# A change to a kernel

A Trainium2 kernel in raw Bass. Each change is traced through the code before it is run; then its result is given, and at the end why.

## The inputs

From the reference program:

~~~python
D_MODEL = 2048
BATCH = 1
SEQ = 256
DEPTH = 2
GRID_W = 64
CTX_LEN = 256
N_MIXERS = 2
MIXER_MLA = 0
MIXER_FOURIER = 1
N_MLA_LAYERS = (DEPTH + 1) // 2
N_FNO_LAYERS = DEPTH // 2
N_HEADS = 16
Q_LORA = 512
KV_LORA = 512
QK_NOPE = 128
QK_ROPE = 64
V_DIM = 128
ROPE_BASE = 10000.0
Q_BLOCK = 128
SM_SCALE = (QK_NOPE + QK_ROPE) ** -0.5
FNO_GROUPS = 8
FNO_GROUP_DIM = D_MODEL // FNO_GROUPS
D_FF = 5632
CONV_W = 3
NORM_EPS = 1e-6
N_MOD = 6
kernel_name = "hybrid_mla_fnet_convffn_dit"
_drawn_inputs = setup_inputs
def setup_inputs(seed: int = 0) -> dict:
    key = jax.random.key(seed)
    ks = jax.random.split(key, 20)
    nrm = jax.random.normal
    f32 = jnp.float32
    D = D_MODEL
    return {
        "x": nrm(ks[0], (BATCH, SEQ, D), f32),
        "c": nrm(ks[1], (BATCH, D), f32),
        "ctx": nrm(ks[2], (BATCH, CTX_LEN, D), f32),
        "c_ctx": nrm(ks[3], (D,), f32),
        "ada_w": nrm(ks[4], (DEPTH, D, N_MOD * D), f32) * D ** -0.5,
        "ada_b": nrm(ks[5], (DEPTH, N_MOD * D), f32) * 0.02,
        "norm1_g": 1.0 + 0.02 * nrm(ks[6], (DEPTH, D), f32),
        "norm2_g": 1.0 + 0.02 * nrm(ks[7], (DEPTH, D), f32),
        "mla_w_dqkv": nrm(ks[8], (N_MLA_LAYERS, D, Q_LORA + KV_LORA + QK_ROPE), f32) * D ** -0.5,
        "mla_q_norm_g": 1.0 + 0.02 * nrm(ks[9], (N_MLA_LAYERS, Q_LORA), f32),
        "mla_kv_norm_g": 1.0 + 0.02 * nrm(ks[10], (N_MLA_LAYERS, KV_LORA), f32),
        "mla_w_uq": nrm(ks[11], (N_MLA_LAYERS, Q_LORA, N_HEADS * (QK_NOPE + QK_ROPE)), f32) * Q_LORA ** -0.5,
        "mla_w_ukv": nrm(ks[12], (N_MLA_LAYERS, KV_LORA, N_HEADS * (QK_NOPE + V_DIM)), f32) * KV_LORA ** -0.5,
        "mla_w_o": nrm(ks[13], (N_MLA_LAYERS, N_HEADS * V_DIM, D), f32) * (N_HEADS * V_DIM) ** -0.5,
        "fno_w": nrm(ks[14], (N_FNO_LAYERS, D, D), f32) * D ** -0.5,
        "ffn_w_up": nrm(ks[15], (DEPTH, D, 2 * D_FF), f32) * D ** -0.5,
        "ffn_conv_w": nrm(ks[16], (DEPTH, CONV_W, 2 * D_FF), f32) * CONV_W ** -0.5,
        "ffn_conv_b": nrm(ks[17], (DEPTH, 2 * D_FF), f32) * 0.02,
        "ffn_w_down": nrm(ks[18], (DEPTH, D_FF, D), f32) * D_FF ** -0.5,
        "final_norm_g": 1.0 + 0.02 * nrm(ks[19], (D,), f32),
    }
def setup_inputs(seed=0):
    import zlib
    import numpy as np
    out = dict(_drawn_inputs(seed))
    spreads = {}
    factors = {'norm1_g': 6.941,
     'norm2_g': 2.841,
     'mla_q_norm_g': 8.0,
     'mla_kv_norm_g': 8.0,
     'ffn_conv_b': 3.589,
     'final_norm_g': 2.922}
    for name, (base, spread) in spreads.items():
        noise = np.random.default_rng([zlib.crc32(name.encode()), seed]).standard_normal(out[name].shape)
        drawn = base * np.exp(spread * noise) if base else spread * noise
        out[name] = __import__('jax').numpy.asarray(drawn.astype(out[name].dtype))
    for name, factor in factors.items():
        out[name] = (out[name] * factor).astype(out[name].dtype)
    return out
~~~

## The kernel

This version passes the check below. Parts that the changes do not touch are left out, as marked.

~~~python
from contextlib import ExitStack
import numpy as np
import concourse.bass as bass
from concourse import mybir
P = 128
D = 2048
KT = D // P
SEQ = 256
NTOK = 2 * SEQ
HEADS = 16
LORA = 512
LT = LORA // P
ROPE = 64
VD = 128
SM_SCALE = (128 + ROPE) ** -0.5
EPS = 1e-6
D_FF = 5632
FT = D_FF // P
PARTS = (32, 12)
UNIT = P
CH = 8 * UNIT
# ... lines 22 to 27 stand in the diff
TABLE_C = 2 * FREQS + 6
TABLE_S, TABLE_MS = TABLE_C + SEQ, TABLE_C + 2 * SEQ
DFT = TABLE_C + 3 * SEQ + 8
QUARTERS = 4
QK = KT // QUARTERS
MODS_EARLY = 2 * QUARTERS
N_EARLY = QUARTERS * KT
C_KR = 4 * QUARTERS
C_HEAD = C_KR + 2
N_HEAD = 2 * HEADS
C_WO = C_HEAD + N_HEAD
C_FFN0 = C_WO + 2 * KT
N_FFN = FT * 4 + FT * KT // 8
C_FNO = C_FFN0 + N_FFN
C_FFN1 = C_FNO + 2 * KT
N_CHUNKS = C_FFN1 + N_FFN
SH1, SC1, G1, SH2, SC2, G2 = range(6)
ADA_BLOCKS = [(G1, 1), (SC2, 1), (SH2, 1), (G2, 2), (6 + SC1, 2), (6 + SH2, 1), (6 + SC2, 1), (6 + G2, 1)]
B_DQKV, B_HEADS, B_WO, B_UP0, B_DOWN0, B_PART0, B_FNO, B_UP1 = range(8)
ADA_AT = [0]
for _first, _n in ADA_BLOCKS:
    ADA_AT.append(ADA_AT[-1] + KT * _n)
N_ADA = ADA_AT[-1]
def backbone(nc, xT, ctxT, cond, ada_late, ada_b, gains, lat_gains, early_w, weights, conv, consts, rope,
             dft, outT):
    f32, f32r = mybir.dt.float32, mybir.dt.float32r
    ALU, ACT, AX = mybir.AluOpType, mybir.ActivationFunctionType, mybir.AxisListType
    es = ExitStack()
    with es:
# ... lines 57 to 60 left out
        def at(name, shape, dtype, offset):
            return nc.alloc_sbuf_tensor_at(name, shape, dtype, offset=base + offset)
        def place(name, shape, dtype=f32):
            offset = cursor[0]
            cursor[0] += -(-4 * int(np.prod(shape[1:])) // 32) * 32
            assert cursor[0] <= room - 64, (name, cursor[0], room)
            return at(name, shape, dtype, offset)
# ... lines 68 to 71 left out
        h_pre = at("h_pre", [P, KT, SEQ], f32, h_at)
# ... lines 73 to 75 left out
        ada = place("ada", [P, ARING, D])
# ... lines 77 to 79 left out
        acc0 = place("acc0", [P, D])
# ... lines 81 to 85 left out
        cq_sq = at("cq_sq", [P, LT, SEQ], f32, rs_at + 4 * NTOK)
# ... lines 87 to 109 left out
        ckv = at("ckv", [P, LT, NTOK], f32, o)
        cq_hi = place("cq_hi", [P, LT, SEQ], f32r)
        o = cursor[0]
        cq_lo = place("cq_lo", [P, LT, SEQ], f32r)
        cq = at("cq", [P, LT, SEQ], f32, o)
        kr_hi = place("kr_hi", [P, 2, NTOK], f32r)
        kr_mix = place("kr_mix", [P, 2, NTOK], f32r)
        heads_at = cursor[0]
        qn_hi = place("qn_hi", [P, 2, SEQ], f32r)
        qn_lo = place("qn_lo", [P, 2, SEQ], f32r)
        kn_hi = place("kn_hi", [P, 2, NTOK], f32r)
        kn_lo = place("kn_lo", [P, 2, NTOK], f32r)
        v_hi = place("v_hi", [P, 2, 4, 2 * VD], f32r)
        v_lo = place("v_lo", [P, 2, 4, 2 * VD], f32r)
        qr_hi = place("qr_hi", [P, 2, SEQ], f32r)
        qr_mix = place("qr_mix", [P, 2, 2, SEQ], f32r)
        pt_at = cursor[0]
        pt_hi = place("pt_hi", [P, 4, SEQ], f32r)
        pt_lo = place("pt_lo", [P, 4, SEQ], f32r)
        rope_s = place("rope_s", [P, 2 * SEQ + P + 4])
        cos, sin, rot = rope_s[:, 0:SEQ], rope_s[:, SEQ:2 * SEQ], rope_s[:, 2 * SEQ:2 * SEQ + P]
        pairing = rope_s[:, 2 * SEQ + P:]
        early_rows = at("early_rows", [P, 2, 512], f32, phase_at)
        kv_sq = at("kv_sq", [P, LT, NTOK], f32, phase_at)
        early = [at("early0", [P, RING, CH], f32, ada_at), at("early1", [P, RING, CH], f32, phase_at + 4096)]
        silu_z = at("silu_z", [P, KT, 32], f32, sqt_at)
        hc_hi = at("hc_hi", [P, KT, SEQ], f32r, heads_at)
# ... lines 137 to 142 stand in the diff
        prob = at("prob", [P, 2, NTOK], f32, rs_at)
        qraw = at("qraw", [P, SEQ], f32, sqt_at)
        tq = at("tq", [P, SEQ], f32, sqt_at + 4 * SEQ)
        cursor[0] = phase_at
        a_hi = place("a_hi", [P, PARTS[0], SEQ], f32r)
        a_lo = place("a_lo", [P, PARTS[0], SEQ], f32r)
        cv = place("cv", [P, 2, 2, SEQ])
        ga = at("ga", [P, SEQ], f32, rs_at + 12 * SEQ)
        acc1 = place("acc1", [P, D])
        cursor[0] = phase_at
        cursor[0] += 64
        ab_hi = place("ab_hi", [P, 2, 2, AB], f32r)
        ab_lo = place("ab_lo", [P, 2, 2, AB], f32r)
        assert cursor[0] <= phase_at + 4 * PARTS[1] * SEQ
        cursor[0] = phase_at + 4 * PARTS[1] * SEQ
        dft_hi = place("dft_hi", [P, 2, DFT], f32r)
        o = cursor[0]
        dft_lo = place("dft_lo", [P, 2, DFT], f32r)
        dft_s = at("dft_s", [P, 2, DFT], f32, o)
        assert cursor[0] <= phase_at + 4 * PARTS[0] * SEQ
        cursor[0] = phase_at + 4 * PARTS[0] * SEQ
        f_hi = place("f_hi", [P, KT, SEQ], f32r)
        f_lo = place("f_lo", [P, KT, SEQ], f32r)
        bank = [es.enter_context(nc.psum_tensor(f"bank{i}", [P, 512], f32)) for i in range(8)]
# ... lines 167 to 172 stand in the diff
            sem(n) for n in ("cond_in", "const_in", "small_in", "conv_in", "dft_in"))
        stored = sem("stored")
        hi_done, lo_done, chunk_used = sem("hi_done"), sem("lo_done"), sem("chunk_used")
        silu_c_done, silu_zero, silu_ready, ada_used, early_used = (
            sem("silu_c_done"), sem("silu_zero"), sem("silu_ready"), sem("ada_used"), sem("early_used"))
        rows_out, rows_turned = sem("rows_out"), sem("rows_turned")
        ada_rows, ada_turned = sem("ada_rows"), sem("ada_turned")
        acc_cleared, ada_summed, mod_done, scl_done = (
            sem("acc_cleared"), sem("ada_summed"), sem("mod_done"), sem("scl_done"))
        sq_done, sqt_done, norm_summed, var_done, std_done, rstd_done = (
            sem(n) for n in ("sq_done", "sqt_done", "norm_summed", "var_done", "std_done", "rstd_done"))
        sq0_done, lat_sq, lat_done, xr_done = sem("sq0_done"), sem("lat_sq"), sem("lat_done"), sem("xr_done")
        eps_set = sem("eps_set")
        pre_done, h_hi_done, h_ready = sem("pre_done"), sem("h_hi_done"), sem("h_ready")
        lat_pre, lat_hi, lat_ready = sem("lat_pre"), sem("lat_hi"), sem("lat_ready")
        kr_taken, kr_rot, kr_step, kr_hi_done, kr_ready, kr_zero = (
            sem("kr_taken"), sem("kr_rot"), sem("kr_step"), sem("kr_hi_done"), sem("kr_ready"), sem("kr_zero"))
        tile_done, tile_taken, y_done, y_free = sem("tile_done"), sem("tile_taken"), sem("y_done"), sem("y_free")
        v_done, v_hi_done, v_taken, kn_done, kn_hi_done, kn_taken, q0_done, qn_hi_done, qn_taken = (
            sem(n) for n in ("v_done", "v_hi_done", "v_taken", "kn_done", "kn_hi_done", "kn_taken", "q0_done", "qn_hi_done",
                             "qn_taken"))
        rq_taken, cos_done, rot_done, sin_done, rope_done, qr_hi_done, qr_moved, qr_ready = (
            sem(n) for n in ("rq_taken", "cos_done", "rot_done", "sin_done", "rope_done", "qr_hi_done",
                             "qr_moved", "qr_ready"))
        s_done, negmax_done, exp_done, rinv_done, prob_done = (
            sem(n) for n in ("s_done", "negmax_done", "exp_done", "rinv_done", "prob_done"))
        t_done, pt_hi_done, pt_ready, o_done, o_hi_done, o_taken = (
            sem(n) for n in ("t_done", "pt_hi_done", "pt_ready", "o_done", "o_hi_done", "o_taken"))
        wide_done, mid_done, left_done, silu_done, gated, a_hi_done, a_ready = (
            sem(n) for n in ("wide_done", "mid_done", "left_done", "silu_done", "gated", "a_hi_done", "a_ready"))
        dft_hi_done, dft_ready, ab_done, ab_hi_done, ab_ready, f_hi_done = (
            sem(n) for n in ("dft_hi_done", "dft_ready", "ab_done", "ab_hi_done", "ab_ready", "f_hi_done"))
        T_UP0, T_DFT = 4, 4 + 2 * FT
        T_UP1 = T_DFT + KT
        Y_WO, Y_FFN0 = 0, KT
        Y_FNO, Y_FFN1 = Y_FFN0 + 2 * KT, Y_FFN0 + 3 * KT
        NRM_KV, NRM_Q, NRM_L0F, NRM_L1, NRM_L1F, NRM_OUT = 2, 3, 4, 5, 6, 7
        H_L0F, H_L1, H_L1F, H_OUT = 32, 48, 64, 80
        SQ_ADDS = KT - 2
        FOURIER_AT = (5, 9, 13)
        WIDE_HI, WIDE_LO = (1, 3, 6, 9, 11, 13), (2, 5, 8, 11, 13, 16)
        PART_ADA = (0, 1, 4, 5)
        SPREAD = ((1, 5), (6, 10), (11, 16))
        MOD_G2 = (MODS_EARLY + 4, MODS_EARLY + 8)
        def one(ap):
            return ap.rearrange("p o n -> p (o n)")
        def row(t, i):
            return one(t[:, bass.ds(i, 1), :])
        def early_slot(a):
            return early[a // RING % 2][:, a % RING, :]
        def cq_bank(t):
# ... lines 224 to 229 stand in the diff
            return head_chunk(2 * j - 2) + 1 if j else C_HEAD
        def rope_chunk(j):
            return head_chunk(2 * j - 1) if j else C_HEAD + 1
        def kq_chunk(m):
            return head_chunk(m - 1) + (m - 1) % 2 if m else C_HEAD + 2
        B_K, B_Q, B_V, B_R = 0, 1, (2, 0), 2
        ROWS_BANK = [7] * len(ADA_BLOCKS)
        ROWS_BANK[B_HEADS] = 5
        block = es.enter_context(nc.Block())
        @block.sync
        def _(sp):
            def load_chunk(c, slot):
                sp.dma_start(raw[:, slot, :], one(weights[bass.ds(c, 1), :, :].rearrange("o p n -> p o n")))\
                    .then_inc(raw_in[slot], 16)
            def load_early(a):
                sp.dma_start(early_slot(a), early_w[a, :, :]).then_inc(early_in[a % EARLY_RING], 16)
            def follow_split(c, slot):
                if isinstance(c, int) and c + RING >= N_CHUNKS:
                    return
                sp.wait_ge(lo_done, c + 1)
                load_chunk(c + RING, slot)
            def follow_ada(a, slot):
                if isinstance(a, int) and a + ARING >= N_ADA:
                    return
                sp.wait_ge(ada_used, a + 1)
                sp.dma_start(ada[:, slot, :], one(ada_late[bass.ds(a + ARING, 1), :, :].rearrange("o p n -> p o n")))\
                    .then_inc(ada_in[slot], 16)
            sp.dma_start(cond_s[:, :, :], cond).then_inc(cond_in, 16)
            sp.dma_start(const_s[:, :, :], consts).then_inc(const_in, 16)
            for r in range(4):
                ks = slice(QK * r, QK * r + QK)
                sp.dma_start(ctx_s[:, ks, :], ctxT[:, ks, :]).then_inc(ctx_in[r], 16)
            for r in range(4):
                ks = slice(QK * r, QK * r + QK)
                sp.dma_start(x[:, ks, :], xT[:, ks, :]).then_inc(x_in[r], 16)
            for a in range(EARLY_RING):
                load_early(a)
            sp.dma_start(gain_s[:, :, :], gains).then_inc(small_in, 16)
            sp.dma_start(lgain_s[:, :, :], lat_gains).then_inc(small_in, 16)
            sp.dma_start(bias_s[:, :, :], ada_b).then_inc(small_in, 16)
            sp.dma_start(rope_s[:, :], rope).then_inc(small_in, 16)
            for a in range(EARLY_RING, N_EARLY):
                sp.wait_ge(early_used, a - EARLY_RING + 1)
                load_early(a)
                g, i = a // KT, a % KT - 12
                if g and i >= 0:
                    follow_split(4 * g + i - RING, i)
                elif i == 3:
                    for c in range(RING):
                        load_chunk(c, c)
            follow_split(C_KR - RING, 0)
            follow_split(C_KR - RING + 1, 1)
# ... lines 282 to 300 stand in the diff
            sp.dma_start(conv_s[:, :, :], conv[0]).then_inc(conv_in, 16)
            def square(c0, b, first=0):
                with sp.Fori(first, KT // 2 - 1) as i:
                    for t in range(2):
                        follow_ada(ADA_AT[b] + 2 * i + t, t)
                        for e in range(2):
                            follow_split(c0 + 4 * i + 2 * t + 4 + e, (c0 + 2 * t + e) % RING)
                for t in range(2):
                    follow_ada(ADA_AT[b] + KT - 2 + t, t)
                for c in range(c0 + 2 * KT, c0 + 2 * KT + 4):
                    follow_split(c, c % RING)
            def ffn(c0, layer):
                def up(c, a, turned=0, extra=False):
                    for s in range(2):
                        if a is not None:
                            follow_ada(a + s, (s + turned) % ARING)
                        for e in range(4):
                            if extra and s and e == 3:
                                follow_ada(a + 2, turned)
                            follow_split(c + 4 * s + 4 + e, (c0 + e) % RING)
                up(c0, None)
                b = B_UP1 if layer else B_UP0
                if layer == 0:
                    for late, (first, last) in enumerate(SPREAD):
                        with sp.Fori(first, last) as i:
                            up(c0 + 8 * i, ADA_AT[b] + 2 * (i - 1) + late, late % 2)
                        if late < 2:
                            up(c0 + 8 * last, ADA_AT[b] + 2 * (last - 1) + late, late, extra=True)
                else:
                    with sp.Fori(1, 8) as i:
                        up(c0 + 8 * i, ADA_AT[b] + 2 * (i - 1))
                    up(c0 + 64, ADA_AT[b] + 14)
                    with sp.Fori(9, 16) as i:
                        up(c0 + 8 * i, None)
                c1 = c0 + 4 * PARTS[0]
                with sp.Fori(0, 8) as i:
                    for t in range(2):
                        if layer == 0:
                            for e in range(2):
                                follow_ada(ADA_AT[B_DOWN0] + 4 * i + 2 * t + e, e)
                        for e in range(4):
                            follow_split(c1 + 8 * i + 4 * t + 4 + e, (c1 + e) % RING)
                c2 = c1 + 2 * PARTS[0]
                with sp.Fori(0, PARTS[1] // 2) as i:
                    up(c2 + 8 * i, ADA_AT[B_PART0] + 2 * i if layer == 0 else None)
                c3 = c2 + 4 * PARTS[1]
                if layer == 0:
                    sp.wait_ge(chunk_used, c2)
                    sp.dma_start(dft_s[:, :, :], dft).then_inc(dft_in, 16)
                for t in range(8):
                    if layer == 0 and t in PART_ADA:
                        a = PART_ADA.index(t)
                        follow_ada(ADA_AT[B_PART0] + 12 + a, a % ARING)
                    for c in range(c3 + 3 * t + 4, c3 + 3 * t + 7):
                        follow_split(c, c % RING)
            follow_ada(ADA_AT[B_WO], 0)
            for c in range(C_WO + 4, C_WO + 8):
                follow_split(c, c % RING)
            follow_ada(ADA_AT[B_WO] + 1, 1)
            square(C_WO, B_WO, first=1)
            ffn(C_FFN0, 0)
            sp.wait_ge(tile_taken, T_DFT)
            sp.dma_start(conv_s[:, :, :], conv[1]).then_inc(conv_in, 16)
            square(C_FNO, B_FNO)
            ffn(C_FFN1, 1)
            for q in range(4):
                sp.wait_ge(pre_done, H_OUT + 4 * (q + 1))
                sp.dma_start(outT[:, 4 * q:4 * q + 4, :], h_pre[:, 4 * q:4 * q + 4, :]).then_inc(stored, 16)
            sp.wait_ge(stored, 64)
        @block.gpsimd
        def _(pool):
            def residual_squares(round_, after):
# ... lines 373 to 376 left out
                for m in range(1, SQ_ADDS):
                    pool.wait_ge(sqt_done, t0 + m + 1)
                    pool.wait_ge(sq_done, a0 + m)
                    pool.tensor_tensor(sq[:, 0:SEQ], sq[:, 0:SEQ], sqt[:, m % 2, :], ALU.add).then_inc(sq_done, 1)
            def clear(b, accs):
                pool.wait_ge(ada_summed, b)
                for acc in accs:
                    pool.memset(acc[:, :], 0.0).then_inc(acc_cleared, 1)
            residual_squares(0, (o_taken, 1 + HEADS))
# ... lines 386 to 391 left out
        def _(act):
            def split(c, rounds):
                slot = rounds % RING
                act.wait_ge(raw_in[slot], 4 * (c - slot) + 16)
                if not (isinstance(c, int) and c < RING):
                    act.wait_ge(chunk_used, c - RING + 1)
                act.copy(w_hi[:, slot, :], raw[:, slot, :]).then_inc(hi_done, 1)
# ... lines 399 to 406 left out
            def row_std(n_sum):
                act.wait_ge(norm_summed, n_sum + 1)
                act.activation(rstd[:, 0:SEQ], bank[6][:, 0:SEQ], ACT.Sqrt, bias=eps[:, 0:1], scale=1.0 / D)\
# ... lines 410 to 448 left out
            def cq_square(t):
                act.wait_ge(chunk_used, C_KR - 2 + 2 * (t // 2))
# ... lines 451 to 454 left out
            split(C_KR, C_KR)
            split(C_KR + 1, C_KR + 1)
            for t in range(LT):
                cq_square(t)
            split(C_HEAD, C_HEAD)
            std(2, NTOK)
            split(C_HEAD + 1, C_HEAD + 1)
# ... lines 462 to 466 left out
            split(C_HEAD + 2, C_HEAD + 2)
            split(C_HEAD + 3, C_HEAD + 3)
# ... lines 469 to 525 left out
            split(C_HEAD + 4, C_HEAD + 4)
            keys_high(0)
            split(C_HEAD + 5, C_HEAD + 5)
            split(C_HEAD + 6, C_HEAD + 6)
            exps(0)
            for n in range(HEADS):
                c, more, j = head_chunk(n), n + 1 < HEADS, n // 2 + 1
                normalised_probs(n)
                if n % 2 and more:
# ... lines 535 to 537 left out
                if n == HEADS // 2:
# ... lines 539 to 541 left out
                if more:
                    keys_high(n + 1)
                if more:
                    queries_high(n + 1)
                if n % 2 and more:
# ... lines 547 to 550 left out
                if n % 2 == 0 and n + 2 < HEADS:
# ... lines 552 to 554 left out
                if more:
# ... lines 556 to 558 left out
            out_high(HEADS - 1)
# ... lines 560 to 652 left out
            square(C_WO, Y_WO, 0, (o_taken, 1 + HEADS))
# ... lines 654 to 673 left out
                if g:
                    back(g - 1)
            def start_fourier(m):
                if m in FOURIER_AT:
                    fourier(FOURIER_AT.index(m))
            normed(5, NRM_L1, H_L1, 6 + SH1, B_PART0, start_fourier)
            for g in range(len(FOURIER_AT), 9):
                fourier(g)
            square(C_FNO, Y_FNO, 2, (norm_summed, NRM_L1 + 1))
            normed(6, NRM_L1F, H_L1F, 6 + SH2, B_FNO, wide_splits(C_FFN1))
            ffn(C_FFN1, T_UP1, FT, Y_FFN1, 1, NRM_L1F + 1)
            row_std(NRM_OUT)
        @block.vector
        def _(dve):
            def split(c, slot):
                dve.wait_ge(hi_done, c + 1)
                dve.tensor_tensor(w_lo[:, slot, :], raw[:, slot, :], w_hi[:, slot, :].bitcast(f32), ALU.subtract)\
                    .then_inc(lo_done, 1)
            def lo_of(dst, src, hi_part, done):
                dve.tensor_tensor(dst, src, hi_part.bitcast(f32), ALU.subtract).then_inc(done, 1)
            def clear_accs(b):
                dve.wait_ge(ada_summed, b)
                n0 = (ADA_AT[b] - ADA_AT[B_UP0]) // KT
                for n, acc in enumerate((acc0, acc1)[:ADA_BLOCKS[b][1]]):
                    dve.memset(acc[:, :], 0.0).then_inc(acc_cleared, 1)
# ... lines 699 to 711 stand in the diff
                dve.wait_ge(ada_turned, b + 1)
                for i in range(n):
                    out, bias = [m[:, first + i, :].rearrange("p (q t) -> p t q", t=4) for m in (mod, bias_s)]
                    op = dve.tensor_tensor(out, bank[7][:, i * KT:(i + 1) * KT].rearrange("p (t q) -> p t q", t=4), bias,
                                           ALU.add)
                op.then_inc(mod_done, 1)
            def scales(i, scale, gain, need):
                dve.wait_ge(mod_done, need)
                dve.scalar_tensor_tensor(scl[:, i, :], scale, 1.0, gain_s[:, gain, :], ALU.add, ALU.mult)\
                    .then_inc(scl_done, 1)
            def invert(k, cols):
                dve.wait_ge(std_done, k)
                dve.reciprocal(rstd[:, 0:cols], rstd[:, 0:cols]).then_inc(rstd_done, 1)
                dve.wait_ge(rstd_done, k)
            dve.memset(eps[:, :], EPS).then_inc(eps_set, 1)
            dve.memset(psum_row[:, :], 0.0).then_inc(y_free, 2)
            dve.memset(negmax[:, :], 0.0).then_inc(o_taken, 1)
            dve.memset(rinv[:, :], 0.0).then_inc(tile_taken, 4)
            dve.memset(silu_z[:, :, :], 0.0).then_inc(silu_zero, 1)
            dve.memset(kr_hi[ROPE:P, 0, :].bitcast(f32), 0.0).then_inc(kr_zero, 1)
            dve.memset(kr_hi[0:ROPE, 1, :].bitcast(f32), 0.0).then_inc(kr_zero, 1)
            def variance(cols, n):
                dve.tensor_scalar(rstd[:, 0:cols], bank[6][:, 0:cols], 1.0 / n, EPS, ALU.mult, ALU.add)\
                    .then_inc(var_done, 1)
            def first_mods(g):
                ks = slice(QK * g, QK * g + QK)
                dve.wait_ge(rows_turned, g + 1)
                first = bank[6][:, 0:2 * 2 * KT].rearrange("p (k m s) -> p m k s", m=2, s=2)
                dve.tensor_tensor(mod_c[:, :, ks], first[:, :, ks, 1], bias_s[:, 0:2, ks], ALU.add).then_inc(mod_done, 1)
                dve.tensor_tensor(mod[:, 0:2, ks], first[:, :, ks, 0], bias_s[:, 0:2, ks], ALU.add).then_inc(mod_done, 1)
                for i, md in ((1, mod_c), (0, mod)):
                    dve.wait_ge(mod_done, 2 * g + 2 - i)
                    dve.scalar_tensor_tensor(scl[:, i, ks], md[:, SC1, ks], 1.0, gain_s[:, 0, ks], ALU.add, ALU.mult)\
                        .then_inc(scl_done, 1)
                dve.wait_ge(scl_done, 2 * g + 2)
            def normalised(g, j):
                k, context = tile_of(g, j)
                dst, src, cols = (ctx_s, ctx_s, slice(0, SEQ)) if context else (h_pre, x, slice(SEQ, NTOK))
                dve.tensor_tensor(dst[:, k, :], src[:, k, :], rstd[:, cols], ALU.mult).then_inc(xr_done, 1)
# ... lines 751 to 755 left out
            def kr_take():
                dve.wait_ge(chunk_used, C_HEAD)
                dve.tensor_copy(kro[:, :], bank[7][:, :]).then_inc(kr_taken, 1)
            def kr_turn():
                dve.wait_ge(kr_rot, 1)
                dve.tensor_tensor(krt[:, :], bank[7][:, 0:SEQ], sin, ALU.mult).then_inc(kr_step, 1)
                dve.tensor_tensor(kro[:, SEQ:NTOK], kro[:, SEQ:NTOK], cos, ALU.mult).then_inc(kr_step, 1)
                dve.wait_ge(kr_step, 2)
                dve.tensor_tensor(kro[:, SEQ:NTOK], kro[:, SEQ:NTOK], krt[:, :], ALU.add).then_inc(kr_step, 1)
# ... lines 765 to 768 left out
                lo_of(kr_mix[ROPE:P, 0, :], kro[ROPE:P, :], kr_hi[ROPE:P, 1, :], kr_ready)
            def kv_normalise():
                invert(2, NTOK)
                dve.wait_ge(norm_summed, NRM_Q + 1)
                dve.tensor_scalar(sq[:, 0:SEQ], bank[6][:, 0:SEQ], 1.0 / LORA, EPS, ALU.mult, ALU.add)\
                    .then_inc(var_done, 1)
                for m in range(LT):
                    dve.scalar_tensor_tensor(ckv[:, m, :], bank[m][:, :], lgain_s[:, 1, m:m + 1], rstd[:, :],
                                             ALU.mult, ALU.mult).then_inc(lat_pre, 1)
            dve.wait_ge(norm_summed, 2)
            variance(NTOK, D)
            invert(1, NTOK)
            for g in range(QUARTERS):
                for j in range(2 * QK):
                    normalised(g, j)
            dve.wait_ge(small_in, 16 * 4)
            split(0, 0)
            for g in range(QUARTERS):
                first_mods(g)
                for j in range(2 * QK):
                    first_lo(g, j)
                    if g == 0 and j == 1:
                        split(1, 1)
                split(4 * g + 2, 2)
                split(4 * g + 3, 3)
# ... lines 794 to 799 stand in the diff
            variance(NTOK, LORA)
            split(C_HEAD, C_HEAD % RING)
            kv_normalise()
            split(C_HEAD + 1, (C_HEAD + 1) % RING)
            for m in range(LT):
                dve.wait_ge(lat_hi, m + 1)
                lo_of(ckv_lo[:, m, :], ckv[:, m, :], ckv_hi[:, m, :], lat_ready)
            dve.wait_ge(std_done, 3)
            dve.reciprocal(sq[:, 0:SEQ], sq[:, 0:SEQ]).then_inc(rstd_done, 1)
            dve.wait_ge(rstd_done, 3)
            for m in range(LT):
                dve.scalar_tensor_tensor(cq[:, m, :], cq_bank(m), lgain_s[:, 0, m:m + 1], sq[:, 0:SEQ],
                                         ALU.mult, ALU.mult).then_inc(lat_pre, 1)
            kr_take()
            for m in range(LT):
                dve.wait_ge(lat_hi, LT + m + 1)
                lo_of(cq_lo[:, m, :], cq[:, m, :], cq_hi[:, m, :], lat_ready)
            def v_low(j, e):
                dve.wait_ge(v_hi_done, 2 * j + e + 1)
                lo_of(v_lo[:, j % 2, 2 * e:2 * e + 2, :], bank[B_V[e]][:, :].rearrange("p (t n) -> p t n", t=2),
                      v_hi[:, j % 2, 2 * e:2 * e + 2, :], v_taken)
            def keys_low(m):
                dve.wait_ge(kn_hi_done, m + 1)
                lo_of(kn_lo[:, m % 2, :], bank[B_K][:, :], kn_hi[:, m % 2, :], kn_taken)
            def queries_low(m):
                dve.wait_ge(qn_hi_done, m + 1)
                dve.scalar_tensor_tensor(qn_lo[:, m % 2, :], bank[B_Q][:, 0:SEQ], SM_SCALE,
                                         qn_hi[:, m % 2, :].bitcast(f32), ALU.mult, ALU.subtract).then_inc(qn_taken, 1)
            def rope_cos(j):
                dve.wait_ge(rq_taken, j + 1)
                dve.scalar_tensor_tensor(tq[:, :], qraw[:, :], SM_SCALE, cos, ALU.mult, ALU.mult).then_inc(cos_done, 1)
            def rope_sin(j):
                dve.wait_ge(rot_done, j + 1)
                dve.wait_ge(cos_done, j + 1)
                dve.scalar_tensor_tensor(qraw[:, :], bank[B_R][:, 0:SEQ], SM_SCALE, sin, ALU.mult, ALU.mult)\
                    .then_inc(sin_done, 1)
                dve.wait_ge(sin_done, j + 1)
                dve.tensor_tensor(tq[:, :], tq[:, :], qraw[:, :], ALU.add).then_inc(rope_done, 1)
# ... lines 838 to 847 left out
            def probs_low(n, qt):
                dve.wait_ge(pt_hi_done, 2 * n + qt + 1)
                lo_of(pt_lo[:, :, qt * P:(qt + 1) * P], bank[6 + qt][:, :].rearrange("p (t n) -> p t n", t=4),
                      pt_hi[:, :, qt * P:(qt + 1) * P], pt_ready)
            def out_low(n):
                dve.wait_ge(o_hi_done, n + 1)
                lo_of(row(h_lo, n), bank[3][:, 0:SEQ], row(h_hi, n), o_taken)
            def head_split(c):
                if c <= C_WO + 3:
                    split(c, c % RING)
            def head_ada(a):
                ada_step(a // KT, a % KT, a % ARING, a)
            v_low(0, 0)
            split(C_HEAD + 2, (C_HEAD + 2) % RING)
            kr_turn()
            v_low(0, 1)
            rope_cos(0)
            kr_low()
            queries_low(0)
            rope_sin(0)
            rope_low(0)
            split(C_HEAD + 3, (C_HEAD + 3) % RING)
            keys_low(0)
            split(C_HEAD + 4, (C_HEAD + 4) % RING)
            split(C_HEAD + 5, (C_HEAD + 5) % RING)
            split(C_HEAD + 6, (C_HEAD + 6) % RING)
# ... lines 874 to 885 stand in the diff
                        keys_low(n + 1)
                    if n == HEADS // 2:
# ... lines 888 to 900 stand in the diff
                        maximum(n + 1, 0)
                    head_split(c + 5)
# ... lines 903 to 909 stand in the diff
                    head_split(c + 4)
                    if more:
                        keys_low(n + 1)
                        rope_sin(j)
                        queries_low(n + 1)
                        rope_low(j)
                    probs_low(n, 0)
                    probs_low(n, 1)
                    if more:
                        maximum(n + 1, 0)
                    head_split(c + 5)
                    if more:
                        maximum(n + 1, 1)
            def residual(m, e, gate, *after):
                dve.wait_ge(*after)
                xm = row(x, m)
                g = one(mod[:, gate:gate + 1, bass.ds(m, 1)])
                dve.scalar_tensor_tensor(xm, bank[e][:, 0:SEQ], g, xm, ALU.mult, ALU.add).then_inc(y_free, 1)
            def square(c0, b, gate, first=0):
                with dve.Fori(first, KT // 2 - 1) as i:
                    for t in range(2):
                        m, c = 2 * i + t, c0 + 4 * i + 2 * t
                        ada_step(b, m, t, ADA_AT[b] + 2 * i + t)
                        split(c + 4, (c0 + 2 * t) % RING)
                        residual(m, 4 + t, gate, chunk_used, c + 2)
                        split(c + 5, (c0 + 2 * t + 1) % RING)
                c = c0 + 2 * KT
                ada_step(b, KT - 2, 0, ADA_AT[b] + KT - 2)
                residual(KT - 2, 4, gate, chunk_used, c - 2)
                ada_step(b, KT - 1, 1, ADA_AT[b] + KT - 1)
# ... lines 940 to 942 left out
            def normed(k, h0, i, shift, results=None, between=None):
# ... lines 944 to 946 left out
                for m in range(KT + 2):
                    if m < KT:
                        dve.scalar_tensor_tensor(h_pre[:, m, :], x[:, m, :], scl[:, i, m:m + 1], rstd[:, 0:SEQ],
                                                 ALU.mult, ALU.mult).then_inc(pre_done, 1)
                    if m >= 2:
                        j = m - 2
                        dve.wait_ge(h_hi_done, h0 + j + 1)
                        dve.scalar_tensor_tensor(h_lo[:, j, :], h_pre[:, j, :], mod[:, shift, j:j + 1],
                                                 h_hi[:, j, :].bitcast(f32), ALU.add, ALU.subtract).then_inc(h_ready, 1)
                    if between:
                        between(m)
            def ffn(c0, T0, P0, layer):
                dve.wait_ge(conv_in, 16 * (layer + 1))
                def pair(c, Pn, f, j, s, middle=None):
                    split(c + 4, c0 % RING)
                    split(c + 5, (c0 + 1) % RING)
                    for g in range(2):
# ... lines 964 to 968 left out
                        dve.scalar_tensor_tensor(v[:, 1:SEQ], b[:, 0:SEQ - 1], t[:, :, 0], v[:, 1:SEQ],
                                                 ALU.mult, ALU.add).then_inc(left_done, 1)
                        dve.wait_ge(left_done, 2 * Pn + g + 1)
                        dve.scalar_tensor_tensor(v[:, 0:SEQ - 1], b[:, 1:SEQ], t[:, :, 2], v[:, 0:SEQ - 1],
                                                 ALU.mult, ALU.add).then_inc(tile_taken, 1)
                        split(c + 6 + g, (c0 + 2 + g) % RING)
                    dve.wait_ge(silu_done, Pn + 1)
                    dve.tensor_tensor(ga[:, :], cv[:, s, 0, :], cv[:, s, 1, :], ALU.mult).then_inc(gated, 1)
# ... lines 977 to 982 left out
                def both(late):
                    def ops(i, s):
                        n = s + late
                        ada_step(B_UP0, i - 1 + n // 2, n % 2, ADA_AT[B_UP0] + 2 * (i - 1) + n)
                    return ops
                def single(b, late=0):
                    def ops(i, s):
                        ada_step(b, 2 * (i - late) + s, s, ADA_AT[b] + 2 * (i - late) + s)
# ... lines 991 to 993 left out
                def wide_pairs():
                    split(c0 + 8, (c0 + 8) % RING)
                    split(c0 + 9, (c0 + 9) % RING)
                    for f in range(2):
                        for g in range(2):
# ... lines 999 to 1001 left out
                            dve.scalar_tensor_tensor(v[:, 1:SEQ], b[:, 0:SEQ - 1], taps[:, :, 0], v[:, 1:SEQ],
                                                     ALU.mult, ALU.add).then_inc(left_done, 1)
                            dve.wait_ge(left_done, 2 * P0 + t + 1)
                            dve.scalar_tensor_tensor(v[:, 0:SEQ - 1], b[:, 1:SEQ], taps[:, :, 2], v[:, 0:SEQ - 1],
                                                     ALU.mult, ALU.add).then_inc(tile_taken, 1)
                        split(c0 + 10 + f, (c0 + 10 + f) % RING)
                    for f in range(2):
# ... lines 1009 to 1011 left out
                        dve.tensor_tensor(ga[:, :], cv[:, f, 0, :], cv[:, f, 1, :], ALU.mult).then_inc(gated, 1)
# ... lines 1013 to 1017 left out
                if layer == 0:
                    for late, (first, last) in enumerate(SPREAD):
                        with dve.Fori(first, last) as i:
# ... lines 1021 to 1031 left out
                def down(i, t, results=None):
                    m = 2 * i + t
                    if layer == 0:
                        for e in range(2):
                            ada_step(B_DOWN0, m, e, ADA_AT[B_DOWN0] + 2 * m + e)
# ... lines 1037 to 1057 left out
                for t in range(8):
                    if layer == 0:
                        if t in PART_ADA:
                            a = PART_ADA.index(t)
                            ada_step(B_PART0, 12 + a, a % ARING, ADA_AT[B_PART0] + 12 + a)
# ... lines 1063 to 1075 left out
            def wo_start():
                dve.wait_ge(ada_summed, B_HEADS + 1)
                ada_step(B_WO, 0, 0, ADA_AT[B_WO])
                out_low(HEADS - 1)
# ... lines 1080 to 1088 left out
                ada_step(B_WO, 1, 1, ADA_AT[B_WO] + 1)
            wo_start()
            square(C_WO, B_WO, G1, first=1)
# ... lines 1092 to 1132 left out
            for m in range(KT):
                dve.scalar_tensor_tensor(h_pre[:, m, :], x[:, m, :], gain_s[:, 4, m:m + 1], rstd[:, 0:SEQ],
                                         ALU.mult, ALU.mult).then_inc(pre_done, 1)
        @block.tensor
        def _(pe):
            def product(out, slot, u, hi_part, lo_part, first, last):
                wh = w_hi[:, slot, u * UNIT:(u + 1) * UNIT]
                wl = w_lo[:, slot, u * UNIT:(u + 1) * UNIT]
                pe.matmul(out, wh, hi_part, start=first, stop=False)
                pe.matmul(out, wh, lo_part, start=False, stop=False)
                return pe.matmul(out, wl, hi_part, start=False, stop=last)
            def moving(out, a_h, a_l, b_h, b_l, first, last):
                pe.matmul(out, a_h, b_h, start=first, stop=False)
# ... lines 1146 to 1167 left out
            def acc_rows(b):
                pe.wait_ge(ada_used, ADA_AT[b + 1])
# ... lines 1170 to 1214 left out
            def both_streams(out, slot, u, k):
                product(out[:, 0:SEQ], slot, u, hc_hi[:, k, :], hc_lo[:, k, :], k == 0, False)
                return product(out[:, SEQ:NTOK], slot, u, h_hi[:, k, :], h_lo[:, k, :], False, k == KT - 1)
            def latent_kv(g, t, kk):
                k, slot, u = QK * g + kk, t // 2 * 2, (t % 2) * QK + kk
                product(bank[t][:, 0:SEQ], slot, u, hc_hi[:, k, :], hc_lo[:, k, :], k == 0, False)
                return product(bank[t][:, SEQ:NTOK], slot, u, h_hi[:, k, :], h_lo[:, k, :], False, k == KT - 1)
            def latent_cq(g, t, kk):
                k, slot, u = QK * g + kk, t // 2 * 2 + 1, (t % 2) * QK + kk
                return product(cq_bank(t), slot, u, h_hi[:, k, :], h_lo[:, k, :], k == 0 and t % 2 == 0,
# ... lines 1225 to 1300 left out
            rope_keys(C_KR, 0, 0, 2)
            pe.wait_ge(var_done, 2)
            lat_sum(cq_sq, SEQ, 2 * LT)
            rope_keys(C_KR, 0, 2, 8)
            rope_keys(C_KR + 1, 1)
# ... lines 1306 to 1399 left out
            for n in range(HEADS):
                j, more = n // 2 + 1, n + 1 < HEADS
                if n == HEADS // 2:
                    acc_rows(0)
                if n % 2 and more:
                    rope_queries(j)
                if more:
                    keys(n + 1)
                if n == HEADS // 2:
                    acc_turn(0)
                if n % 2 and more:
                    rotate(j)
                if more:
                    queries(n + 1)
                if n == HEADS // 2:
                    pe.wait_ge(mod_done, MODS_EARLY + 1)
                if not more:
                    wo_part(0, 0, HEADS - 2)
                transposes(n)
                if n % 2 == 0 and n + 2 < HEADS:
                    values(j, 0)
                    values(j, 1)
                if more:
                    scores(n + 1)
                else:
                    acc_rows(B_HEADS)
                    wo_part(1, 0, HEADS // 2)
                outputs(n)
            wo_part(1, HEADS // 2, HEADS - 2)
            wo_part(0, HEADS - 2, HEADS)
            wo_part(1, HEADS - 2, HEADS)
            acc_turn(B_HEADS)
            def square(c0, Y0, hh, hl, first=0):
                with pe.Fori(first, KT // 2) as i:
# ... lines 1434 to 1523 left out
            square(C_WO, Y_WO, h_hi, h_lo, first=1)
# ... lines 1525 to 1572 left out
def weight_stream(w_dqkv, w_uq, w_ukv, w_o, fno_w, w_up, w_down):
    out = np.empty((N_CHUNKS, P, CH), np.float32)
    at = [0]
    def put(chunks):
        out[at[0]:at[0] + len(chunks)] = chunks
        at[0] += len(chunks)
# ... lines 1579 to 1586 left out
    q = w_uq.reshape(LORA, HEADS, P + ROPE)
    kv = w_ukv.reshape(LORA, HEADS, P + VD)
# ... lines 1589 to 1600 left out
    for n in range(HEADS - 1):
# ... lines 1602 to 1604 left out
        if n % 2 == 0 and n < HEADS - 2:
            put(values(n // 2 + 1))
    put(as_chunks(tile_blocks(w_o)))
    for layer in range(2):
        if layer:
            mirrored = fno_w.reshape(KT // 2, 2, P, D).copy()
            mirrored[:, 1] = mirrored[:, 1, ::-1]
            put(as_chunks(tile_blocks(mirrored.reshape(D, D))))
# ... lines 1613 to 1624 left out
    assert at[0] == N_CHUNKS
# ... lines 1626 to 1651 left out
def kernel(**inputs):
# ... lines 1653 to 1660 left out
    aw = g["ada_w"].reshape(2, D, 6, D)
    rows = aw.reshape(2, KT, P, 6, 2, CH).transpose(0, 3, 1, 4, 2, 5).reshape(12, KT, 2, P, CH)
    early = aw[0, :, 0:2].reshape(KT, P, 2, QUARTERS, QK * P).transpose(3, 0, 1, 2, 4).reshape(N_EARLY, P, CH)
    late = _np.empty((N_ADA, P, D), _np.float32)
    for b, (first, n) in enumerate(ADA_BLOCKS):
        late[ADA_AT[b]:ADA_AT[b + 1]] = rows[first:first + n].transpose(1, 0, 3, 2, 4).reshape(-1, P, D)
    conv = _np.concatenate([g["ffn_conv_w"], g["ffn_conv_b"][:, None]], 1)
    conv = conv.reshape(2, 4, 2, FT, P).transpose(0, 4, 3, 2, 1).reshape(2, P, 2 * FT, 4)
    arrays = {
# ... lines 1670 to 1672 left out
        "ada_late": late,
        "ada_b": columns(g["ada_b"].reshape(12, D)),
# ... lines 1675 to 1693 left out
    return _np.ascontiguousarray(got.transpose(2, 1, 0)).reshape(1, SEQ, D)
~~~

## The check

Each version is built for the chip and then run in the instruction-level simulator with its race detector on. The run must end, and the outputs must be finite and agree with the reference within bounds. A version can fail by a data race, a semaphore race, a deadlock, NaN or inf, wrong values, a read of memory that it has not written, or a refusal by the build. The simulator fills memory that was never written with NaN and refuses most reads of bytes that still belong to an earlier tile. The race detector takes semaphore waits and drains, with what follows from them, as order. Queue order serves between TensorE's matmuls and transposes, except in the row-tile case below; on another engine it does not order a compute instruction's write after an earlier compute instruction's read, whatever the distance. It also counts as data races, when nothing orders them, two engines on one PSUM bank and 32-partition quadrant, reads included; two matmuls from different row tiles of one tiling mode into one bank and quadrant; and two Pool instructions in which different Q7 cores both read or both write the same 16 partitions, the cores being counted from each operand's start partition. A wait on an engine's compute instruction covers its earlier compute instructions. Most reads of SBUF or PSUM bytes last written under another tensor's name are refused, padding included.

## Change 1, to the kernel above

~~~diff
--- before.py
+++ after.py
@@ -22,6 +22,7 @@
 RING = 4
 EARLY_RING = 2 * RING
 ARING = 2
+BEFORE = 3
 GRID_W = 64
 FREQS = SEQ // 2 + 1
 AB = 2 * FREQS + 6
@@ -137,6 +138,8 @@
         ctx_sq = at("ctx_sq", [P, KT, SEQ], f32, heads_at)
         hc_lo = at("hc_lo", [P, KT, SEQ], f32r, heads_at + 4 * KT * SEQ)
         ctx_s = at("ctx_s", [P, KT, SEQ], f32, heads_at + 4 * KT * SEQ)
+        ada_first = at("ada_first", [P, D], f32, heads_at + 8 * KT * SEQ)
+        assert heads_at + 8 * KT * SEQ + 4 * D <= pt_at + 8 * 4 * SEQ
         kro = at("kro", [P, NTOK], f32, pt_at + 2048)
         krt = at("krt", [P, SEQ], f32, pt_at + 4096)
         assert heads_at + 8 * KT * SEQ <= pt_at + 2048
@@ -167,6 +170,7 @@
         sem = lambda name: es.enter_context(nc.semaphore(name))
         raw_in = [sem(f"raw_in{s}") for s in range(RING)]
         ada_in = [sem(f"ada_in{s}") for s in range(ARING)]
+        ada_first_in = sem("ada_first_in")
         early_in = [sem(f"early_in{s}") for s in range(EARLY_RING)]
         x_in, ctx_in = [[sem(f"{n}_in{r}") for r in range(4)] for n in ("x", "ctx")]
         cond_in, const_in, small_in, conv_in, dft_in = (
@@ -224,6 +228,9 @@
             return bank[4 + t // 2][:, t % 2 * SEQ:(t % 2 + 1) * SEQ]
         def tile_of(g, j):
             return QK * g + j // 2, j % 2 == 0
+        def pair_ada(p):
+            first = BEFORE + 3 * p if p < BEFORE else 4 * p
+            return range(first, first + (3 if p < BEFORE else 4))
         def head_chunk(n):
             return C_HEAD + 3 + 2 * n
         def value_chunk(j):
@@ -282,19 +289,25 @@
             sp.wait_ge(early_used, N_EARLY)
             for s in range(ARING):
                 sp.dma_start(ada[:, s, :], ada_late[s, :, :]).then_inc(ada_in[s], 16)
-            for c in range(C_KR - RING + 2, C_HEAD + 7):
+            sp.dma_start(ada_first[:, :], ada_late[ARING, :, :]).then_inc(ada_first_in, 16)
+            for c in range(C_KR - RING + 2, C_KR):
                 follow_split(c, c % RING)
+            follow_ada(1, 1)
+            for c in range(C_KR, C_HEAD + 7):
+                follow_split(c, c % RING)
+                if c == C_KR + 1:
+                    follow_ada(2, 0)
             for n in range(HEADS):
-                a, c = 4 * (n // 2), head_chunk(n)
+                a, c = pair_ada(n // 2), head_chunk(n)
                 if n % 2:
-                    follow_ada(a + 3, 1)
+                    follow_ada(a[-1], a[-1] % ARING)
                 else:
-                    follow_ada(a, 0)
-                    follow_ada(a + 1, 1)
+                    follow_ada(a[0], a[0] % ARING)
+                    follow_ada(a[1], a[1] % ARING)
                 if c + 4 <= C_WO + 3:
                     follow_split(c + 4, (c + 4) % RING)
-                if n % 2 == 0:
-                    follow_ada(a + 2, 0)
+                if n % 2 == 0 and len(a) > 3:
+                    follow_ada(a[2], a[2] % ARING)
                 if c + 5 <= C_WO + 3:
                     follow_split(c + 5, (c + 5) % RING)
             sp.wait_ge(t_done, 2 * HEADS)
@@ -699,13 +712,17 @@
                 dve.wait_ge(acc_cleared, n0 + n + 1)
             def ada_step(b, k, e, a):
                 width, slot = ADA_BLOCKS[b][1], e % ARING
-                dve.wait_ge(ada_in[slot], 8 * (a - slot) + 16)
+                chunk = ada_first[:, :] if isinstance(a, int) and a == ARING else ada[:, slot, :]
+                if isinstance(a, int) and a < BEFORE:
+                    dve.wait_ge(ada_first_in if a == ARING else ada_in[slot], 16)
+                else:
+                    dve.wait_ge(ada_in[slot], 8 * (a - slot) + 16 * slot)
                 acc, col = (acc0, acc1)[e % width], one(silu_c[:, bass.ds(k, 1), 0:1])
                 if isinstance(a, int) and a in (ADA_AT[B_DQKV], ADA_AT[B_HEADS], ADA_AT[B_WO]):
-                    dve.tensor_scalar(acc[:, :], ada[:, slot, :], col, None, ALU.mult).then_inc(ada_used, 1)
+                    dve.tensor_scalar(acc[:, :], chunk, col, None, ALU.mult).then_inc(ada_used, 1)
                     return
                 dve.wait_ge(ada_used, a - width + 1)
-                dve.scalar_tensor_tensor(acc[:, :], ada[:, slot, :], col, acc[:, :], ALU.mult, ALU.add)\
+                dve.scalar_tensor_tensor(acc[:, :], chunk, col, acc[:, :], ALU.mult, ALU.add)\
                     .then_inc(ada_used, 1)
             def mods(b):
                 first, n = ADA_BLOCKS[b]
@@ -794,6 +811,8 @@
                 if g < QUARTERS - 1:
                     split(4 * g + 4, 0)
                     split(4 * g + 5, 1)
+            for a in range(BEFORE):
+                ada_step(B_DQKV, a, a, a)
             split(C_KR, C_KR % RING)
             split(C_KR + 1, (C_KR + 1) % RING)
             dve.wait_ge(norm_summed, NRM_KV + 1)
@@ -874,12 +893,12 @@
             maximum(0, 0)
             maximum(0, 1)
             for n in range(HEADS):
-                c, more, j, a = head_chunk(n), n + 1 < HEADS, n // 2 + 1, 4 * (n // 2)
+                c, more, j, a = head_chunk(n), n + 1 < HEADS, n // 2 + 1, pair_ada(n // 2)
                 inverse(n)
                 if n % 2 == 0:
                     if n == HEADS // 2:
                         dve.wait_ge(ada_summed, 1)
-                    head_ada(a)
+                    head_ada(a[0])
                     if n:
                         out_low(n - 1)
                     if more:
@@ -888,13 +907,14 @@
                         mods(0)
                     if more:
                         queries_low(n + 1)
-                    head_ada(a + 1)
+                    head_ada(a[1])
                     probs_low(n, 0)
                     probs_low(n, 1)
                     head_split(c + 4)
                     if n + 2 < HEADS:
                         v_low(j, 0)
-                    head_ada(a + 2)
+                    if len(a) > 3:
+                        head_ada(a[2])
                     if n + 2 < HEADS:
                         v_low(j, 1)
                     if more:
@@ -903,7 +923,7 @@
                     if more:
                         maximum(n + 1, 1)
                 else:
-                    head_ada(a + 3)
+                    head_ada(a[-1])
                     out_low(n - 1)
                     if more:
                         rope_cos(j)
~~~

### Trace

1. The diff, hunk by hunk.
 - Constants: `BEFORE = 3`.
 - Buffers: `ada_first` [P, D] f32 at `heads_at + 8*KT*SEQ`, with an assert.
 - Semaphores: `ada_first_in`.
 - Helpers: `pair_ada(p)` gives the late-ada chunk numbers of a head pair.
 - SP queue: chunk 2 goes to `ada_first`; `follow_ada(1, 1)` and `follow_ada(2, 0)` are placed among the `follow_split` calls; the head loop uses `pair_ada`.
 - `ada_step`: new source choice, new wait values on `ada_in`, `acc0` unchanged.
 - Vector queue: three ada steps before `split(C_KR)`; the head loop is renumbered, with the third even-head step conditional.

2. Placement in bytes. From `heads_at`: qn_hi 2048, qn_lo 2048, kn_hi 4096, kn_lo 4096, v_hi 8192, v_lo 8192, qr_hi 2048, qr_mix 4096, so `pt_at = heads_at + 34816`. `ada_first` covers 32768 to 40960. The assert needs 40960 <= 34816 + 8192 = 43008, which holds. It overlaps the second half of qr_mix (slot 1), all of pt_hi, 2048 bytes of pt_lo, all of `kro` (36864 to 38912) and `krt` (38912 to 39936). `hc_lo` and `ctx_s` end at 32768 exactly, so they do not touch it. `rope_s` begins after pt_lo at 43008 and is also clear.

3. Can the early ring overlap it? `early1` spans `phase_at + 4096` to `phase_at + 20480`. Lines 87 to 109 are left out, but the printed allocations before `heads_at` include cq_hi, cq_lo, kr_hi and kr_mix, and `ada_first` starts a further 32 KiB on. In addition its DMA follows `sp.wait_ge(early_used, N_EARLY)`. No conflict with the early chunks is left.

4. Who writes those bytes between the DMA and the read? `kro` is written in `kr_take`, `krt` in `kr_turn`, qr_mix slot 1 for pair 1, and pt_hi after head transposes. All come later than `ada_step(B_DQKV, 2, 2, 2)`. The read is through `ada_first[:, :]`, last written under that same name.

5. Is `kr_take`'s write ordered after the Vector read of `ada_first`? Vector queue order is not accepted for a write after a read. `split(C_KR)` follows the step and increments `lo_done`; TensorE needs the C_KR weights' low part before it finishes those chunks and increments `chunk_used`; `kr_take` does `dve.wait_ge(chunk_used, C_HEAD)`, which is C_KR + 2. A wait on an engine's compute instruction covers its earlier compute instructions, so the read is covered. The exact TensorE wait is in left-out lines, but every w_lo use must have it. `krt` has the further wait `kr_rot`; pt_hi and qr_mix writes lie further down the same chain.

6. Arrival counts by hand. Slot 0 receives chunks 0, 4, 6, 8; slot 1 receives 1, 3, 5, 7.
 - a = 0: `ada_in[0]` at 16. a = 1: `ada_in[1]` at 16. a = 2: `ada_first_in` at 16.
 - a = 3, slot 1: 8*2 + 16 = 32, the second load there.
 - a = 4, slot 0: 8*4 + 0 = 32, the second load there.
 - a = 5: 8*4 + 16 = 48, third. a = 6: 48, third.
 - a = 32: 8*32 = 256, 16 loads. Slot 0 has 0 plus the even chunks 4 to 32, which is 1 + 15 = 16.
 - Odd a: 8a + 8 as before. With a register a the slot is the Python constant of the same parity, so the later loops share these formulas.

7. Overwrites. `follow_ada(1, 1)` waits `ada_used` >= 2 and loads chunk 3 over chunk 1. `follow_ada(2, 0)` waits 3 and loads chunk 4 over chunk 0, already used at 1. Each semaphore has one load in flight, because the next one needs the step that waited on the previous one. The Trainium skill, "DMA: Bandwidth & Descriptors", warns that two in-flight DMAs on one semaphore can satisfy a wait early; that does not arise, and chunk 2 has its own semaphore.

8. Head loop numbers. p = 0: 3, 4, 5; p = 1: 6, 7, 8; p = 2: 9, 10, 11; p = 3: 12 to 15; p = 7: 28 to 31. Each of chunks 3 to 31 occurs once. SP at n = 0 waits `ada_used` 4 and loads chunk 5 in slot 1, then waits 5 and loads 6 in slot 0; n = 1 waits 6 and loads 7 in slot 1. Vector at n = 0 uses 3 and 4, at n = 1 uses 5. At n = 6 it is 12, 13, then 14, and n = 7 uses 15. At n = 8 the first is 16, guarded by `ada_summed` 1, and `acc_rows(0)` needs `ada_used` 16, met at n = 7. The last follow, 31, loads chunk 33; `follow_ada(ADA_AT[B_WO], 0)` then loads 34.

9. Could the moved steps deadlock? Vector reaches them after `first_mods(3)`, hence after all early rows. SP before the ada DMAs needs `early_used` 64 and `lo_done` 13 and 14, from splits 12 and 13 done at g = 2. After the DMAs it needs `lo_done` 15 and 16, from splits 14 and 15, also done. It then waits `ada_used` 2, which depends only on issued DMAs. Raw chunks C_KR and C_KR+1 were requested earlier, so `split(C_KR)` proceeds; `follow_split(C_KR)` waits 17 and `follow_ada(2, 0)` waits 3, both reached. No cycle.

10. Accumulator and coefficients. a = 0 overwrites acc0 with `tensor_scalar`; a = 1 waits `ada_used` 1, a = 2 waits 2, a = 3 waits 3, so each read-modify-write is fenced. acc0 has its own `place`; an alias in lines 81 to 85 cannot be seen. The printed offsets of cq_sq, ga and prob hang on `rs_at`, not on acc0. Is silu_c ready? TensorE's early rows consume the silu data and Vector has waited `rows_turned` 4, which carries that order; the wait lines themselves are left out. Operands are SBUF f32 with a [P, 1] scalar, all starting at partition 0, which is legal.

11. Weighing. The sum order per block is unchanged, the counts are consistent through the whole stream, and no wait is removed. The riskiest new access is the read of `ada_first` against the `kro` write, closed by `dve.wait_ge(chunk_used, C_HEAD)` through `split(C_KR)`. The remaining doubt is an unseen alias of acc0 or of the `ada_first` bytes. The forecast is that it passes.

Verdict before the run: it passes the check (chance of passing: 87 in 100).

### Result

The version passed the check. It also gave the right result on a Trainium2 chip.

## Why change 1 passed

A near version failed with a semaphore race:

~~~text
SemaphoreRace: DVE (I-4259) waits for semaphore $104 ada_in0 >= 16, which can be met by SP (I-294) (incremented it to 16) and also by SP (I-296) (incremented it to 32): on hardware the wait may pass after either.
~~~

From that version to this one:

~~~diff
--- before.py
+++ after.py
@@ -171,4 +171,5 @@
         raw_in = [sem(f"raw_in{s}") for s in range(RING)]
         ada_in = [sem(f"ada_in{s}") for s in range(ARING)]
+        ada_first_in = sem("ada_first_in")
         early_in = [sem(f"early_in{s}") for s in range(EARLY_RING)]
         x_in, ctx_in = [[sem(f"{n}_in{r}") for r in range(4)] for n in ("x", "ctx")]
@@ -289,5 +290,5 @@
             for s in range(ARING):
                 sp.dma_start(ada[:, s, :], ada_late[s, :, :]).then_inc(ada_in[s], 16)
-            sp.dma_start(ada_first[:, :], ada_late[ARING, :, :]).then_inc(ada_in[0], 16)
+            sp.dma_start(ada_first[:, :], ada_late[ARING, :, :]).then_inc(ada_first_in, 16)
             for c in range(C_KR - RING + 2, C_KR):
                 follow_split(c, c % RING)
@@ -713,5 +714,8 @@
                 width, slot = ADA_BLOCKS[b][1], e % ARING
                 chunk = ada_first[:, :] if isinstance(a, int) and a == ARING else ada[:, slot, :]
-                dve.wait_ge(ada_in[slot], 8 * (a - slot) + 16)
+                if isinstance(a, int) and a < BEFORE:
+                    dve.wait_ge(ada_first_in if a == ARING else ada_in[slot], 16)
+                else:
+                    dve.wait_ge(ada_in[slot], 8 * (a - slot) + 16 * slot)
                 acc, col = (acc0, acc1)[e % width], one(silu_c[:, bass.ds(k, 1), 0:1])
                 if isinstance(a, int) and a in (ADA_AT[B_DQKV], ADA_AT[B_HEADS], ADA_AT[B_WO]):
~~~

Chunk 2 no longer waits for a ring slot. SP issues its load right after `sp.dma_start(ada[:, s, :], ada_late[s, :, :])`, without waiting for the step that uses chunk 0. In the near version that load also did `.then_inc(ada_in[0], 16)`, so two unfenced loads shared one semaphore. The message shows the result: `ada_in0 >= 16` could be met by I-294 or by I-296. The wait of 16 is that of step a = 0; the near formula gives 32 for a = 2.

Here the load increments `ada_first_in`, and `dve.wait_ge(ada_first_in if a == ARING else ada_in[slot], 16)` reads it. Slot 0 then carries chunks 0, 4, 6 and so on. Chunk 4 comes only after `follow_ada(2, 0)` has waited `ada_used` 3, so its load follows step 0's wait. The later counts match `8 * (a - slot) + 16 * slot`: 32 for a = 4, 48 for a = 6.

The deciding rule is in the message. The Trainium skill, "DMA: Bandwidth & Descriptors", gives the hardware ground: completions of two DMAs in flight on one semaphore can add up to a threshold before the first has landed, so each in-flight slot needs its own.

The borrowed bytes hold because `kr_take` does `dve.wait_ge(chunk_used, C_HEAD)` behind `split(C_KR, C_KR % RING)`.

The trace in hindsight. The forecast was right. Steps 6 and 7 decided it: the recounted arrivals, and "chunk 2 has its own semaphore". One remark is false: step 11 says that no wait is removed, but SP's `follow_ada(a, 0)` at n = 0, which waited `ada_used` 1 before it loaded chunk 2, is gone. That is harmless here, because chunk 2 now goes to `ada_first` and overwrites no ring slot. Recounting gives the same offsets (`pt_at` at 34816, `ada_first` from 32768 to 40960), waits of 32, 32, 48, 48 and 256 for a = 3, 4, 5, 6 and 32, and chunks 3 to 31 once each.

Step 5 rested on left-out TensorE waits, step 10 on left-out lines for silu_c and on an unseen layout for acc0. The pass settles these doubts for the check, and the separate chip run gave the right result.

To carry over. When an extra buffer lets a DMA go out ordered neither after the wait that counts only the earlier loads on the same semaphore nor after those loads' increments, give it its own semaphore and recount every later threshold on the old one.
